# A change to a kernel

A Trainium2 kernel in raw Bass. Each change is traced through the code before it is run; then its result is given, and at the end why.

## The inputs

From the reference program:

~~~python
D_MODEL = 1024
BATCH = 1
SEQ = 512
DEPTH = 2
HEAD_DIM = 64
ROT_DIM = HEAD_DIM // 4
ROPE_THETA = 500000.0
A_GROUPS = ((128, 1), (512, 4), (2048, 16))
A_HEADS = 8
B_HEADS = D_MODEL // (2 * HEAD_DIM)
D_FF = ((8 * D_MODEL // 3 + 255) // 256) * 256
CONV_WIDTH = 3
Q_BLOCK = 128
N_A_LAYERS = DEPTH // 2
N_B_LAYERS = DEPTH - N_A_LAYERS
NORM_EPS = 1e-6
SUBLN_EPS = 1e-5
NEG_INF = -1e30
kernel_name = "yoco_dilated_diffattn_convffn_block"
~~~

The reference program's inputs, by name, type and shape:

~~~text
x: float32 [1, 512, 1024]
c: float32 [1, 1024]
positions: int32 [1, 512]
mod_mix_w: float32 [2, 1024, 3072]
mod_mix_b: float32 [2, 3072]
mod_ffn_w: float32 [2, 1024, 3072]
mod_ffn_b: float32 [2, 3072]
norm_pre_mix: float32 [2, 1024]
norm_post_mix: float32 [2, 1024]
norm_pre_ffn: float32 [2, 1024]
norm_post_ffn: float32 [2, 1024]
ffn_w_gate: float32 [2, 1024, 2816]
ffn_w_up: float32 [2, 1024, 2816]
ffn_conv_w: float32 [2, 3, 2816]
ffn_conv_b: float32 [2, 2816]
ffn_w_down: float32 [2, 2816, 1024]
a_w_qkv: float32 [1, 1024, 4608]
a_w_o: float32 [1, 512, 1024]
kv_norm: float32 [1024]
kv_mod_w: float32 [1024, 2048]
kv_mod_b: float32 [2048]
b_w_k: float32 [1024, 1024]
b_w_v: float32 [1024, 1024]
b_w_q: float32 [1, 1024, 1024]
b_lambda_q1: float32 [1, 64]
b_lambda_k1: float32 [1, 64]
b_lambda_q2: float32 [1, 64]
b_lambda_k2: float32 [1, 64]
b_subln: float32 [1, 128]
b_w_o: float32 [1, 1024, 1024]
~~~

## The kernel

This version passes the check below. Parts that the changes do not touch are left out, as marked.

~~~python
import math
from contextlib import ExitStack
import numpy as np
import concourse.bass as bass
from concourse import mybir
F32 = mybir.dt.float32
F32R = mybir.dt.float32r
BF16 = mybir.dt.bfloat16
I32 = mybir.dt.int32
ALU = mybir.AluOpType
ACT = mybir.ActivationFunctionType
AX = mybir.AxisListType
P = 128
HEAD_DIM = 64
# ... lines 15 to 27 left out
        self.stream, self.k, self.step, self.before = stream, k, step, before
# ... lines 29 to 39 left out
    def done(self, sig, ahead=0):
        return self._number(sig, ahead, 1)
# ... lines 42 to 47 left out
    def passed(self, stream, events=1):
        self.n[stream] = self.n.get(stream, 0) + events
# ... lines 50 to 68 left out
            c.n[s] = self.start.get(s, 0) + self.turns * v
        c.turn, c.per = None, {}
        return False
def yoco_trunk(nc, x, c, positions, mod_mix_w, mod_mix_b, mod_ffn_w, mod_ffn_b,
               norm_pre_mix, norm_post_mix, norm_pre_ffn, norm_post_ffn,
               ffn_w_gate, ffn_w_up, ffn_conv_w, ffn_conv_b, ffn_w_down,
               a_w_qkv, a_w_o, kv_norm, kv_mod_w, kv_mod_b, b_w_k, b_w_v,
               b_w_q, b_lambda_q1, b_lambda_k1, b_lambda_q2, b_lambda_k2, b_subln, b_w_o, out):
    _, T, D = x.shape
    FF = ffn_w_gate.shape[2]
    DT = D // P
    FT = FF // P
    NT = T // P
    A_INNER = a_w_o.shape[1]
    PAIRS = A_INNER // P
    HEADS_B = b_w_q.shape[2] // P
    PAIRS_0 = 20
    PAIRS_LATE = 8
    LAG = 2
    SPREADS = (8, 10)
    WARM, WARM_START, WARM_SUMS = 12, 8, 12
    assert (T, D, NT) == (512, 1024, CLASSES) and FT == 22 and PAIRS == 4 and HEADS_B == 8
    MIX, FFN, KV = (0, 3 * DT), (6 * DT, 9 * DT), 12 * DT
    NMOD = 14 * DT
    C_ROW, PRE_MIX, POST_MIX, PRE_FFN, POST_FFN, KVN = 0, DT, 3 * DT, 5 * DT, 7 * DT, 9 * DT
    NVEC = 10 * DT
    CONV = 4 * FT
    with ExitStack() as ctx:
        def sb(name, shape, dt=F32, where=ctx):
            return where.enter_context(nc.sbuf_tensor(name, shape, dt))
        x_tok = sb("x_tok", [P, NT, D])
        raw = sb("raw", [P, 3, 1024])
        whi = sb("whi", [P, 3, 1024], F32R)
        wlo = sb("wlo", [P, 3, 1024], F32R)
        with ExitStack() as odd_mem:
            qk_odd = [sb(name, [P, T], F32R, odd_mem) for name in ("qhi2", "qlo2", "khi2", "klo2")]
        with ExitStack() as last_mem:
            last_row_b = sb("last_row_b", [P, 2, D], F32R, last_mem)
        mraw = sb("mraw", [P, 2, DT // 2, 2 * P])
        macc = sb("macc", [P, DT, P])
        identf = sb("identf", [P, P])
        onesf = sb("onesf", [P, P])
# ... lines 111 to 127 left out
        tmp = sb("tmp", [P, 4, T])
# ... lines 129 to 185 left out
        osb1 = tmp[:, 2, :].rearrange("p (n d) -> p n d", n=NT)
        oraw = tmp[:, 3, :].rearrange("p (n d) -> p n d", n=NT)
# ... lines 188 to 205 left out
        ps = pb("ps", [P, 8, T])
# ... lines 207 to 231 left out
        acc_free = signal("acc_free", "bank", 3)
        t_ready = signal("t_ready", "tjob")
        t_free = signal("t_free", "tjob", 2)
        m_landed = signal("m_landed", "mod", 2, 16)
        m_summed = signal("m_summed", "mod", before=2)
        s_ready = signal("s_ready", "group")
# ... lines 238 to 240 left out
        b_pv = signal("b_pv", "group")
# ... lines 242 to 276 left out
        full_front = signal("full_front", "norm")
# ... lines 278 to 280 left out
        n_ready = signal("n_ready", "norm")
# ... lines 282 to 329 left out
        def score_banks(head, group):
            return (2, 3) if (head + group) % 2 == 0 else (4, 7)
        def unit_cols(n):
            first = P if n == 1 else 0
            return slice(first, first + (n + 1) * P)
# ... lines 335 to 345 left out
        def tile_cols(j):
            return slice(j * P, (j + 1) * P)
# ... lines 348 to 355 left out
        def _(sp):
            at = Count(sp)
            def load(src, cols=P):
                sp.wait_ge(*at.done(lo_ready, -3))
                k = src.shape[1]
                dst = raw[:, at.at("chunk", 3), 0:k * cols].rearrange("p (k n) -> p k n", n=cols)
# ... lines 362 to 368 left out
            def columns(w, start, cols=P):
                return w[:, bass.ds(start, cols)].rearrange("(k p) n -> p k n", p=P)
# ... lines 371 to 375 left out
            def load_values(g, n):
                sp.wait_ge(*at.done(lo_ready, -3))
                first, cols = (g * 3 + 2) * A_INNER, value_cols(g)
                src = a_w_qkv[0][2 * n * P:(2 * n + 2) * P, first:first + cols]
                sp.dma_start(raw[:, at.at("chunk", 3), 0:2 * cols].rearrange("p (k n) -> p k n", n=cols),
# ... lines 381 to 412 left out
            def load_ffn(layer):
                def gate_up(ft):
                    load(columns(ffn_w_gate[layer], ft * P))
                    load(columns(ffn_w_up[layer], ft * P))
                for ft in range(FT):
                    gate_up(ft)
# ... lines 419 to 446 left out
        def _(pe):
            at = Count(pe)
            def product(out_, w, rhs_hi, rhs_lo, first, last):
                slot, cols = w
                pe.matmul(out_, whi[:, slot, cols], rhs_hi, start=first, stop=False)
                pe.matmul(out_, whi[:, slot, cols], rhs_lo, start=False, stop=False)
                return pe.matmul(out_, wlo[:, slot, cols], rhs_hi, start=False, stop=last)
            def project(rhs, k0, k1, ksteps=DT, first=True, last=True, stride=P, col0=0, done=True, open_=True):
                bank = acc[at.at("bank", 3)]
                slot = at.at("chunk", 3)
                if open_:
                    if first:
                        pe.wait_ge(*at.done(acc_free, -3))
                    pe.wait_ge(*at.done(lo_ready))
                for k in range(k0, k1):
                    mm = product(bank[:], (slot, slice(k * stride + col0, k * stride + col0 + P)), rhs[0](k), rhs[1](k),
# ... lines 463 to 484 left out
            def mod_columns(n0, n):
                pe.wait_ge(*at.done(m_summed, -1))
                columns_of([macc[:, n0 + j, :] for j in range(n)])
# ... lines 488 to 492 left out
            def spread_gain(diag):
                pe.wait_ge(*at.done(diag_ready))
                at.passed("diag")
                bank = job()
                job_done(pe.matmul(bank, onesf[:], diag, start=True, stop=True))
            def token_products(hi, lo, slot, t, k, first, last):
                return row_products(hi, lo, whi[:, slot, :], wlo[:, slot, :], t, k, first, last)
            def row_products(hi, lo, row_hi, row_lo, t, k, first, last):
                for n, (part, w) in enumerate(((hi, row_hi), (hi, row_lo), (lo, row_hi))):
                    for half in range(2):
                        mm = pe.matmul(ps[:, 2 * t + half, :], part[:, k, tile_cols(t)], w[:, half * 512:half * 512 + 512],
                                       start=(first and n == 0), stop=(last and n == 2))
                return mm
            def enter(h, buffers):
                banks, slots = [], []
                for b in range(3):
                    pe.wait_ge(*at.done(acc_free, b - 3))
                    banks.append(acc[(at.n.get("bank", 0) + b) % 3])
                    slots.append((at.n.get("chunk", 0) + b) % 3)
                hi, lo = h
                for half in range(2):
                    cols = slice(2 * P * half, 2 * P * half + 2 * P)
                    for b in range(3):
                        if half == 0:
                            pe.wait_ge(*at.done(lo_ready, b))
                        for k in range(DT):
                            if b == 0 and k == 0:
                                pe.wait_ge(*at.done(n_half, half))
                            if b == 0 and k == DT // 2:
                                pe.wait_ge(*at.done(n_ready, half))
                            mm = product(banks[b][:, cols], (slots[b], slice(k * P, (k + 1) * P)), hi(k)[:, cols], lo(k)[:, cols],
                                         k == 0, k == DT - 1)
                        if half == 0 and b == 1:
                            turn_x(2, buffers)
                            turn_x(3, buffers)
                        if half:
                            mm.then_inc(*at.here(chunk_used, b))
                at.passed("norm", 2)
                at.passed("tok", NT)
                at.passed("tokx", NT)
                at.passed("chunk", 3)
                at.passed("bank", 3)
            def turn_x(t, buffers, norms=1):
                banks = turned_banks(t // 2, norms)
                src = scaled_tile(buffers, t)
                pe.wait_ge(*at.done(u_ready, t | 1))
                pe.wait_ge(*at.done(y_summed, t | 1))
                pe.wait_ge(*at.done(x_rms, t))
                for k in range(DT):
                    col = (k % 2) * 2 * P + (t % 2) * P
                    ins = pe.transpose(ps[:, banks[k // 2], col:col + P], src[:, tile_cols(k)], identf[:])
                ins.then_inc(*at.here(x_turned, t))
            def token_stage(hi, lo, kt, diags=None, gated=False, norms=True, turn_last=None, lead=1):
                def operands(k, b=0):
                    if gated:
                        pe.wait_ge(*at.done(g_ready, k))
                    pe.wait_ge(*at.done(lo_ready, b))
                def spreads():
                    if turn_last is not None:
                        turn_last()
                    for diag in diags or ():
                        spread_gain(diag)
                    pe.wait_ge(*at.done(t_free, -2))
                    pe.wait_ge(*at.done(t_free, -1))
                for b in range(3):
                    pe.wait_ge(*at.done(acc_free, -1 - b))
                for k in range(lead):
                    operands(k, k)
                    for t in (0, 1):
                        token_products(hi, lo, (at.n["chunk"] + k) % 3, t, k, k == 0, False)
                spreads()
                for k in range(kt - 3):
                    if k >= lead:
                        operands(k)
                    for t in range(2 if k < lead else 0, NT):
                        mm = token_products(hi, lo, at.at("chunk", 3), t, k, k == 0, False)
                    mm.then_inc(*at.here(chunk_used))
                    at.passed("chunk")
                slots = [(at.n["chunk"] + b) % 3 for b in range(3)]
                for t in range(NT):
                    for b in range(3):
                        if t == 0:
                            operands(kt - 3 + b, b)
                        mm = token_products(hi, lo, slots[b], t, kt - 3 + b, kt == 3 and b == 0, b == 2)
                        if t == NT - 1:
                            mm.then_inc(*at.here(chunk_used, b))
                            if b < 2 and norms:
                                turn_x(b, buffers_ffn, 2)
                    if t < NT - 1:
                        mm.then_inc(*at.here(y_done))
# ... lines 583 to 618 left out
            def values_chunk(g, c, between=None):
                pe.wait_ge(*at.done(lo_ready))
                slot = at.at("chunk", 3)
                if g == 0 and c in (0, 2):
                    for k in (2 * c, 2 * c + 1):
                        pe.wait_ge(*at.done(h_ready, k))
                        w = slice(k % 2 * value_cols(g), (k % 2 + 1) * value_cols(g))
# ... lines 626 to 633 left out
                for t in range(NT):
# ... lines 635 to 640 left out
                    for k in (2 * c, 2 * c + 1):
                        w = slice(k % 2 * value_cols(g), (k % 2 + 1) * value_cols(g))
# ... lines 643 to 651 left out
            def pair_columns(first, n):
                at.passed("mod", 2 * n)
# ... lines 654 to 677 left out
            def part(half):
# ... lines 679 to 684 left out
                for k in range(half * DT // 2, (half + 1) * DT // 2):
                    mm = product(bank, (slot, slice(k * P, (k + 1) * P)), h[0](k), h[1](k), k == 0, k == DT - 1)
# ... lines 687 to 696 left out
            def values(pair, p, back, ahead=0):
# ... lines 698 to 705 left out
                for e in range(6):
                    for hh in range(2):
                        rows_ = slice(hh * HEAD_DIM, (hh + 1) * HEAD_DIM)
                        cols = slice(pair * P + hh * HEAD_DIM, pair * P + (hh + 1) * HEAD_DIM)
                        tile = (e - 2 if e > 1 else 4 + e) if hh else e
                        v = vA[:, 0, tile, cols] if tile < 4 else vA[:, tile - 3, p, cols]
                        mm = pe.matmul(out_of_class(pair, p)[rows_, :], v, probT[:, hh, tile_cols(e)], start=(e == 0), stop=(e == 5))
                mm.then_inc(*at.here(pv_ready, ahead + p))
            def attend_pair(proj, pair):
                def group_scores(hh, g, cls, passes):
                    r = slice(hh * HEAD_DIM, (hh + 1) * HEAD_DIM)
                    for n in passes:
                        q, k = ((qhi, khi0), (qhi, klo0), (qlo, khi0))[n]
                        keys = slice(0, T) if g == 0 else tile_cols(cls)
# ... lines 720 to 746 left out
                def last_values(p, ks=range(DT)):
                    if p:
                        pe.wait_ge(*at.done(v_out, p - 1 - NT))
                    else:
                        pe.wait_ge(*at.done(lo_ready, ks[0] // 4))
                        pe.wait_ge(*at.done(lo_ready, ks[-1] // 4))
                    for k in ks:
                        slot = (at.n["chunk"] + k // 4) % 3
                        w = slice(k % 4 * 2 * P, (k % 4 + 1) * 2 * P)
# ... lines 756 to 759 left out
                    if p < NT - 1 and ks[-1] == DT - 1:
# ... lines 761 to 794 left out
                else:
# ... lines 796 to 825 left out
                    for diag in (tmp[:, 2, :], tmp[:, 3, :]):
                        spread_gain(diag)
# ... lines 828 to 860 left out
                    if k == PAIRS - 2:
                        turn_x(0, buffers_a)
                        turn_x(1, buffers_a)
                    products(3, k).then_inc(*at.here(chunk_used, k))
                at.passed("ojob", PAIRS + 1)
                at.passed("chunk", PAIRS)
                pe.wait_ge(*at.done(u_ready, 2))
                keep_warm(WARM, ps[:, 4, :])
            output_of_a()
            def late_columns():
                pe.wait_ge(*at.done(m_summed, -1))
                for j, sum_ in enumerate([macc[:, j, :] for j in range(4)] + [macc_late[:, j, :] for j in range(2 * PAIRS_LATE - 4)]):
                    ins = pe.matmul(ps[:, 3, j:j + 1], sum_, onesf[:, 0:1], start=True, stop=True)
                ins.then_inc(*at.here(late_ready))
            def ffn(pairs, norms, buffers):
                h = tiles(hhi, hlo)
                enter(h, buffers)
                for n in range(2 * FT):
                    if n > 2:
                        project(h, 0, DT)
                    ft = n // 2
                    if n % 2 == 0:
                        if LAG <= ft < pairs + LAG:
                            at.passed("mod", 2)
                            mod_columns(2 * ((ft - LAG) % 4), 2)
                        if ft in SPREADS:
                            spread_gain(tmp[:, 3, :])
                if pairs == PAIRS_0:
                    at.passed("mod", 2 * PAIRS_LATE)
                token_stage(ghi, glo, FT, gated=True, norms=norms)
                at.passed("ff", FT)
            ffn(PAIRS_0, True, buffers_a)
            def values_b(g, c, ts):
                slot = at.at("chunk", 3) if g or c == 3 else (at.n["chunk"] + c) % 3
                for t in ts:
                    if g and c == 0:
                        pe.wait_ge(*at.done(v_out, t - NT))
                    for k in (2 * c, 2 * c + 1):
                        w = slice(k % 2 * T, k % 2 * T + T)
                        for n, (a, b) in enumerate(((khi, whi), (khi, wlo), (klo, whi))):
                            mm = pe.matmul(ps[:, V_BANKS[t], :], a[:, k, tile_cols(t)], b[:, slot, w], start=(k == 0 and n == 0), stop=(k == DT - 1 and n == 2))
                    if c == DT // 2 - 1 and t < NT - 1:
                        mm.then_inc(*at.here(v_ready))
                        at.passed("vtok")
                return mm
            def part_of_b(kind, half):
                hi, lo = (khi, klo) if kind else (hhi, hlo)
                bank = ps[:, at.at("abank", 2), :]
# ... lines 909 to 912 left out
                for k in range(half * DT // 2, (half + 1) * DT // 2):
                    mm = product(bank, (slot, slice(k * P, (k + 1) * P)), hi[:, k, :], lo[:, k, :], k == 0, k == DT - 1)
# ... lines 915 to 918 left out
            def enter_b():
# ... lines 920 to 945 left out
                for diag in (tmp[:, 0, :], tmp[:, 1, :]):
                    spread_gain(diag)
# ... lines 948 to 966 left out
            def scores_b(head, group):
                if group == 0:
                    pe.wait_ge(*at.done(qk_lo, 2 * head + 1))
                if head or group == 2:
                    pe.wait_ge(*at.done(b_maxed, 4 * head + (-2, -1, 1)[group]))
                qh, ql, kh, kl = qk_odd if head % 2 else qk_even
                banks = score_banks(head, group)
                for n in GROUPS[group]:
                    for i, (q, k) in enumerate(((qh, kh), (qh, kl), (ql, kh))):
                        for comp in range(2):
                            r = slice(comp * HEAD_DIM, (comp + 1) * HEAD_DIM)
                            mm = pe.matmul(ps[:, banks[comp], unit_cols(n)], q[r, tile_cols(n)], k[r, 0:(n + 1) * P],
                                           start=(i == 0 and n == GROUPS[group][0]), stop=(i == 2), skip_group_check=True)
                mm.then_inc(*at.here(s_ready))
                at.passed("group")
            def turn_b(head, group):
                pe.wait_ge(*at.done(b_read, -1))
                pe.wait_ge(*at.done(joined, 4 * head + GROUPS[group][-1]))
                src = prob1[:, (head + group) % 2, 0, :]
                for e in range(3 if group < 2 else 4):
# ... lines 987 to 996 left out
            def values_of(head, group, jobs=1):
                pe.wait_ge(*at.done(b_read, -jobs))
                if head or group:
                    pe.wait_ge(*at.done(b_out, 4 * head + GROUPS[group][0] - 1))
                for j, n in enumerate(GROUPS[group]):
                    first = unit_cols(n).start // P
                    for e in range(n + 1):
                        mm = pe.matmul(ps[:, 6, tile_cols(j)], aprobT[:, (head + group) % 2, tile_cols(first + e)], vB[:, head, e, :],
                                       start=(e == 0), stop=(e == n))
                mm.then_inc(*at.here(b_pv, 3 * head + group - at.n["group"]))
            def lead_of_b(t, half, ks):
                slots = [(at.n["chunk"] + k) % 3 for k in range(3)]
                for k in ks:
                    pe.wait_ge(*at.done(lo_ready, k))
                    hi, lo = row_of_b(k, slots)
                    cols = slice(half * T, half * T + T)
                    for n, (part, w) in enumerate(((ohi1, hi), (ohi1, lo), (olo1, hi))):
                        mm = pe.matmul(ps[:, 2 * t + half, :], part[:, k, tile_cols(t)], w[:, cols], start=(k == 0 and n == 0), stop=(k == 7 and n == 2))
                return mm
            def fill(head, quarter):
                if head < HEADS_B - 2 or head == HEADS_B - 2 and quarter < 2:
                    part_of_b(quarter // 2, quarter % 2)
                elif head == HEADS_B - 2:
                    pe.wait_ge(*at.done(pair_free, quarter - 4))
                    lead_of_b(0, quarter - 2, (0, 1))
                elif quarter == 0:
                    for k in (2, 3):
                        for half in range(2):
                            lead_of_b(0, half, (k,))
                elif quarter == 1:
                    for k in (4, 5):
                        for half in range(2):
                            lead_of_b(0, half, (k,))
                else:
                    if quarter == 2:
                        pe.wait_ge(*at.done(b_maxed, 4 * head + 2))
                    for half in range(2):
                        lead_of_b(1, half, (0, 1) if quarter == 2 else (2, 3))
            enter_b()
            for head in range(HEADS_B):
                scores_b(head, 0)
                if head:
                    values_of(head - 1, 2)
                fill(head, 0)
                scores_b(head, 1)
                turn_b(head, 0)
                fill(head, 1)
                if head:
                    turn_out_b(head - 1)
                scores_b(head, 2)
                fill(head, 2)
                values_of(head, 0, 2 if head else 1)
                turn_b(head, 1)
                fill(head, 3)
                values_of(head, 1)
                turn_b(head, 2)
            def output_of_b():
                slots = [(at.n["chunk"] + k) % 3 for k in range(3)]
                def products(t, k):
                    return row_products(ohi1, olo1, *row_of_b(k, slots), t, k, k == 0, k == HEADS_B - 1)
                for half in range(2):
                    lead_of_b(1, half, (4, 5))
                values_of(HEADS_B - 1, 2)
                for t in (0, 1):
                    for half in range(2):
                        lead_of_b(t, half, (6,))
# ... lines 1063 to 1088 left out
        def _(act):
# ... lines 1090 to 1108 left out
            def spread_gain(half):
                bank = job_ready()
                job_read(act.activation(gb[:, half * T:half * T + T], bank, ACT.Copy))
            def junk(j):
                return tmp[:, 2 * j:2 * j + 2, :].rearrange("p a n -> p (a n)")
            def token_stage(kt, buffers, norms, split_ahead=0, rows_apart=False):
# ... lines 1115 to 1123 left out
                def square_last_y():
                    act.wait_ge(*at.done(chunk_used, 2 - split[0]))
                    act.wait_ge(*at.done(y_summed, NT - 2))
                    act.activation(tmp[:, 0, :], ps[:, 6, :], ACT.Square, scale=D ** -0.5,
                                   accum_out=Y_SUM[:, NT - 1:NT]).then_inc(*at.here(y_half))
                    act.wait_ge(*at.done(u_half))
                    act.activation(tmp[:, 1, :], ps[:, 7, :], ACT.Square, scale=D ** -0.5,
                                   accum_out=Y_SECOND).then_inc(*at.here(y_summed, NT - 1))
                    at.passed("yhalf")
                def square_y(t):
                    act.wait_ge(*(at.done(chunk_used, 2 - split[0]) if t == NT - 1 else at.done(y_done, t)))
                    if t:
                        act.wait_ge(*at.done(y_summed, t - 1))
                    act.activation(junk(0), token_bank(t).rearrange("p a n -> p (a n)"), ACT.Square, scale=D ** -0.5,
                                   accum_out=Y_SUM[:, t:t + 1]).then_inc(*at.here(y_summed, t))
                def square_x(t):
                    act.wait_ge(*at.done(x_new, t))
                    if t:
                        act.wait_ge(*at.done(x_summed, t - 1))
                    act.activation(junk(1), x_tok[:, t, :], ACT.Square, scale=D ** -0.5,
                                   accum_out=X_SUM[:, t:t + 1]).then_inc(*at.here(x_summed, t))
                def fronts(pair, norm, ahead=0):
                    pre, shift = norm[1:]
                    act.wait_ge(*at.done(x_turned, 2 * pair + 1))
                    act.wait_ge(*at.done(n_ready, ahead - 2))
                    slot = (at.n.get("norm", 0) + ahead) % 2
                    for k in range(DT // 2):
                        ins = act.activation(full[:, slot, k, :], ps[:, turned_banks(pair, len(norms))[k // 2], k % 2 * 2 * P:k % 2 * 2 * P + 2 * P], ACT.Identity,
                                             scale=presc[:, pre * DT + k:pre * DT + k + 1], bias=modc[:, shift + k:shift + k + 1])
                    ins.then_inc(*at.here(full_front, ahead))
                def heads(pair, norm):
                    hi, slot = norm[0], at.n.get("norm", 0) % 2
                    for half, made in enumerate((full_front, full_back)):
                        act.wait_ge(*at.done(made))
                        ks = slice(half * DT // 2, (half + 1) * DT // 2)
                        act.activation(hi[:, ks, pair * 2 * P:(pair + 1) * 2 * P], full[:, slot, ks, :], ACT.Copy).then_inc(*at.here(n_hi))
                        at.passed("nhi")
                    at.passed("norm")
                if not norms:
                    for t in range(NT - 1):
                        square_y(t)
                    square_last_y()
                else:
                    square_y(0)
                    square_y(1)
                    square_x(0)
                    square_x(1)
                    if rows_apart:
                        fronts(0, norms[0])
                        heads(0, norms[0])
                        square_y(2)
                        square_x(2)
                        for _ in range(3):
                            split_next()
                        square_last_y()
# ... lines 1179 to 1238 left out
            def h_head(k, whole):
                gain, shift = presc[:, k:k + 1], modc[:, MIX[0] + k:MIX[0] + k + 1]
                act.wait_ge(*at.done(m_known, k // 4))
                if whole:
                    act.wait_ge(*at.done(h_ready, k - 3))
                    act.activation(tmp[:, k % 3, :], z0[:, k, :], ACT.Identity, scale=gain, bias=shift)
# ... lines 1245 to 1300 left out
            def attend_pair(proj, pair):
# ... lines 1302 to 1341 left out
                else:
# ... lines 1343 to 1387 left out
                    spread_gain(0)
                    spread_gain(1)
# ... lines 1390 to 1404 left out
            def ffn(layer, pairs):
                def feature_tile(ft):
                    base = layer * CONV
                    act.wait_ge(*at.done(chunk_used))
                    act.activation(tmp[:, 0, :], acc[at.at("bank", 3)], ACT.Identity,
                                   bias=convc[:, base + 3 * FT + ft:base + 3 * FT + ft + 1],
                                   scale=convc[:, base + 2 * FT + ft:base + 2 * FT + ft + 1]).then_inc(*at.here(tap_ready))
                    at.passed("chunk")
                    split_head()
                    act.wait_ge(*at.done(acc_free))
                    act.activation(tmp[:, 1, :], tmp[:, 0, :], ACT.Gelu_apprx_tanh).then_inc(*at.here(gelu_ready))
                    act.wait_ge(*at.done(acc_free, 1))
                    act.activation(ghi[:, ft, :], tmp[:, 2, :], ACT.Copy).then_inc(*at.here(g_hi))
# ... lines 1418 to 1421 left out
                    if LAG <= ft < pairs + LAG:
                        at.passed("tjob")
                    if ft in SPREADS:
                        spread_gain(SPREADS.index(ft))
                act.preload_act_table(ACT.Gelu_apprx_tanh)
                for ft in range(FT):
                    feature_tile(ft)
                    if layer == 0 and ft in (12, 13):
                        table = (cosT, sinT)[ft - 12]
                        act.activation(by_class(tmp[:, 3, :]), classed(table[:]), ACT.Copy).then_inc(*at.here(table_natural))
                        act.wait_ge(*at.done(table_natural))
                        act.activation(table[:], tmp[:, 3, :], ACT.Copy).then_inc(*at.here(table_natural, 1))
# ... lines 1434 to 1452 left out
                act.activation(dst[:], qkB1[:, kind, :], ACT.Copy, **(dict() if kind else dict(scale=SCORE_SCALE))).then_inc(*at.here(qk_hi))
                at.passed("bqk")
            def exp_b(head, n):
                group = 0 if n < 2 else n - 1
                act.wait_ge(*at.done(b_maxed, 4 * head + n))
                for comp in range(2):
                    src = prob1[:, (head + group) % 2, comp, unit_cols(n)]
                    ins = act.activation(src, src, ACT.Exp, scale=-1.0, bias=nmaxB[:, n, comp:comp + 1], accum_out=den[:, n, comp:comp + 1])
                ins.then_inc(*at.here(b_exped, 4 * head + n))
            def read_turned_b(head, group):
                act.wait_ge(*at.done(b_turned))
                if 3 * head + group >= 2:
                    act.wait_ge(*at.done(b_pv, 3 * head + group - 2))
                cols = slice(0, 3 * P if group < 2 else 4 * P)
                act.activation(aprobT[:, (head + group) % 2, cols], ps[:, 5, cols], ACT.Copy).then_inc(*at.here(b_read))
                at.passed("bjob")
            def out_b(head, group):
                act.wait_ge(*at.done(b_pv, 3 * head + group))
                for j, n in enumerate(GROUPS[group]):
                    act.activation(oraw[:, n, :], ps[:, 6, tile_cols(j)], ACT.Copy, scale=rden[:, n, 0:1]).then_inc(*at.here(b_out, 4 * head + n))
                for n in GROUPS[group]:
                    act.wait_ge(*at.done(b_out, 4 * head + n))
                    act.activation(squares, oraw[:, n, :], ACT.Square, accum_out=osum[:, 0, n:n + 1]).then_inc(*at.here(o_square, 4 * head + n))
                    act.wait_ge(*at.done(o_square, 4 * head + n))
            def norm_b(head, n):
                act.wait_ge(*at.done(o_rms, 4 * head + n))
                act.activation(osb1[:, n, :], oraw[:, n, :], ACT.Copy, scale=osum[:, 2, n:n + 1]).then_inc(*at.here(o_normed, 4 * head + n))
            def head_of_out(head):
                act.wait_ge(*at.done(b_turned))
                act.activation(ohi1[:, head, :], ps[:, 5, :], ACT.Copy, scale=small[:, SUBG:SUBG + 1]).then_inc(*at.here(s_chain))
                at.passed("schain")
                at.passed("bjob")
            def split_row(k):
                at.passed("chunk")
                slot = (at.n["chunk"] + 2) % 3
                act.wait_ge(*at.done(w_landed, 2))
                act.activation(row_of_b(k, ())[0], raw[:, slot, :], ACT.Copy).then_inc(*at.here(hi_ready, 2))
            for c in range(DT // 2):
                values_of_b(0, c)
            spread_gain(0)
            spread_gain(1)
            chunk()
            head_of(1, 0)
            chunk()
            head_of(0, 0)
            for c in range(DT // 2):
                values_of_b(1, c)
            for head in range(HEADS_B):
                exp_b(head, 0)
                exp_b(head, 1)
                if head:
                    out_b(head - 1, 2)
                if head < HEADS_B - 1:
                    chunk()
                else:
                    split_row(5)
                read_turned_b(head, 0)
                if head:
                    norm_b(head - 1, 3)
                if head < HEADS_B - 1:
                    head_of(1, head + 1)
                exp_b(head, 2)
                if head:
                    head_of_out(head - 1)
                if head < HEADS_B - 1:
                    chunk()
                exp_b(head, 3)
                out_b(head, 0)
                read_turned_b(head, 1)
                if head < HEADS_B - 1:
                    head_of(0, head + 1)
                if head == HEADS_B - 2:
                    split_row(3)
                    split_row(4)
                if head == HEADS_B - 1:
                    split_row(6)
                norm_b(head, 0)
                norm_b(head, 1)
                out_b(head, 1)
                read_turned_b(head, 2)
                norm_b(head, 2)
            out_b(HEADS_B - 1, 2)
            norm_b(HEADS_B - 1, 3)
            split_row(7)
            head_of_out(HEADS_B - 1)
            at.passed("unit1", 4 * HEADS_B)
            token_stage(HEADS_B, buffers_b, [(hhi, 4, FFN[1])], split_ahead=HEADS_B - 3, rows_apart=True)
            ffn(1, 4)
            token_stage(FT, buffers_ffn, [])
        @block.vector
        def _(dve):
            at = Count(dve)
            def chain(ins):
                ins.then_inc(*at.here(v_chain))
                dve.wait_ge(*at.done(v_chain))
                at.passed("vchain")
            def split_rest(ahead=2):
                slot = (at.n.get("chunk", 0) + ahead) % 3
                dve.wait_ge(*at.done(hi_ready, ahead))
                head = whi[:, slot, :].bitcast(F32)
                dve.tensor_tensor(wlo[:, slot, :], raw[:, slot, :], head, ALU.subtract).then_inc(*at.here(lo_ready, ahead))
            def job_ready():
                dve.wait_ge(*at.done(t_ready))
# ... lines 1556 to 1571 left out
            def token_stage(kt, buffers, norms, late=None, split_ahead=0, rows_apart=False):
# ... lines 1573 to 1583 left out
                def gained_last():
                    first, second = slice(0, T), slice(T, 2 * T)
# ... lines 1586 to 1588 left out
                    dve.wait_ge(*at.done(y_half))
                    dve.tensor_tensor(u[:, 1, first], ps[:, 6, :], gb[:, first], ALU.mult).then_inc(*at.here(u_ready, NT - 1))
                    at.passed("yhalf")
                def gained(t):
                    dve.wait_ge(*at.done(y_summed, t))
                    if t >= 2:
                        dve.wait_ge(*at.done(x_new, t - 2))
                    dve.tensor_tensor(u[:, t % 2, :], token_bank(t).rearrange("p a n -> p (a n)"), gb[:], ALU.mult).then_inc(*at.here(u_ready, t))
                def added(t):
                    dve.wait_ge(*at.done(u_ready, t))
                    dve.wait_ge(*at.done(y_rms, t))
                    dve.scalar_tensor_tensor(x_tok[:, t, :], u[:, t % 2, :], Y_RMS[:, t:t + 1], x_tok[:, t, :],
                                             ALU.mult, ALU.add).then_inc(*at.here(x_new, t))
                def scaled_x(t):
                    dve.wait_ge(*at.done(x_root, t))
                    dve.tensor_scalar(scaled_tile(buffers, t), x_tok[:, t, :], X_RMS[:, t:t + 1], None, ALU.mult).then_inc(*at.here(x_rms, t))
                def backs(pair, norm, ahead=0):
                    pre, shift = norm[2:]
                    dve.wait_ge(*at.done(x_turned, 2 * pair + 1))
                    dve.wait_ge(*at.done(n_ready, ahead - 2))
                    slot = (at.n.get("norm", 0) + ahead) % 2
                    for k in range(DT // 2, DT):
                        ins = dve.tensor_scalar(full[:, slot, k, :], ps[:, turned_banks(pair, len(norms))[k // 2], k % 2 * 2 * P:k % 2 * 2 * P + 2 * P],
                                                presc[:, pre * DT + k:pre * DT + k + 1], modc[:, shift + k:shift + k + 1],
                                                ALU.mult, ALU.add)
                    ins.then_inc(*at.here(full_back, ahead))
                def rests(pair, norm):
                    hi, lo = norm[:2]
                    slot = at.n.get("norm", 0) % 2
                    for half in range(2):
                        dve.wait_ge(*at.done(n_hi))
                        at.passed("nhi")
                        if half:
                            dve.wait_ge(*at.done(full_back))
                        ks, cols = slice(half * DT // 2, (half + 1) * DT // 2), slice(pair * 2 * P, (pair + 1) * 2 * P)
                        dve.tensor_tensor(lo[:, ks, cols], full[:, slot, ks, :], hi[:, ks, cols].bitcast(F32),
                                          ALU.subtract).then_inc(*at.here(n_ready if half else n_half))
                    at.passed("norm")
                dve.wait_ge(*at.done(t_free, -2))
                dve.wait_ge(*at.done(t_free, -1))
                if not norms:
                    for t in range(NT - 1):
                        gained(t)
                        added(t)
                    gained_last()
                    added(NT - 1)
                else:
                    gained(0)
                    added(0)
                    gained(1)
                    added(1)
                    scaled_x(0)
                    scaled_x(1)
                    if rows_apart:
                        backs(0, norms[0])
                        rests(0, norms[0])
# ... lines 1645 to 1687 left out
            def mod_columns(col, n):
                bank = job_ready()
                job_read(dve.tensor_tensor(modc[:, bass.ds(col, n)], bank[:, 0:n], bcol[:, bass.ds(col, n)], ALU.add))
            def mod_half(sums, pair, half):
                sum_ = sums[:, 2 * pair:2 * pair + 2, :].rearrange("p a n -> p (a n)")
                slot = at.at("mod", 2)
# ... lines 1694 to 1705 left out
                at.passed("mod")
# ... lines 1707 to 1761 left out
            diffs = tmp[:, 3, 0:P].bitcast(I32)
# ... lines 1763 to 1804 left out
            def h_rest(k, whole):
                if not whole:
# ... lines 1807 to 1810 left out
                    chain(dve.tensor_scalar(tmp[:, k % 3, :], z0[:, k, :], gain, shift, ALU.mult, ALU.add))
                dve.wait_ge(*at.done(h_hi, k))
                dve.tensor_tensor(hlo[:, k, :], tmp[:, k % 3, :], hhi[:, k, :].bitcast(F32), ALU.subtract).then_inc(*at.here(h_ready, k))
# ... lines 1814 to 1837 left out
            def rope(dst, bank, free, ahead=0):
                part, whole = tmp[:, 0, :], tmp[:, 1, :]
# ... lines 1840 to 1863 left out
            def pair_columns(first, n):
                mod_columns(mod_column(first), 2 * n)
# ... lines 1866 to 1886 left out
            def attend_pair(proj, pair):
# ... lines 1888 to 1945 left out
                else:
# ... lines 1947 to 1969 left out
                    gain_diagonal(0, 0, tmp[:, 2, :])
                    gain_diagonal(0, 1, tmp[:, 3, :])
# ... lines 1972 to 1989 left out
            def ffn(layer, pairs, start, gain):
                def tap(t, ft):
                    col = layer * CONV + t * FT + ft
                    return convc[:, col:col + 1]
                def feature_tile(ft):
                    bank = acc[at.at("bank", 3)]
                    dve.wait_ge(*at.done(tap_ready))
                    for t, shift in ((1, 1), (0, 2)):
                        conv = tmp[:, 0, shift:T]
                        ins = dve.scalar_tensor_tensor(conv, bank[:, 0:T - shift], tap(t, ft), conv, ALU.mult, ALU.add)
                        if t:
                            chain(ins)
                    ins.then_inc(*at.here(acc_free))
# ... lines 2003 to 2006 left out
                    if LAG <= ft < pairs + LAG:
                        mod_columns(start(ft - LAG), 2)
                    if ft < pairs:
                        mod_half(macc, ft % 4, 0)
                    dve.wait_ge(*at.done(gelu_ready))
                    dve.wait_ge(*at.done(chunk_used))
                    if ft:
                        dve.wait_ge(*at.done(g_ready, -1))
                    dve.tensor_tensor(tmp[:, 2, :], bank, tmp[:, 1, :], ALU.mult).then_inc(*at.here(acc_free))
# ... lines 2016 to 2018 left out
                    if ft < pairs:
                        mod_half(macc, ft % 4, 1)
                    dve.wait_ge(*at.done(g_hi))
                    dve.tensor_tensor(glo[:, ft, :], tmp[:, 2, :], ghi[:, ft, :].bitcast(F32), ALU.subtract).then_inc(*at.here(g_ready))
                    at.passed("ff")
                    if ft == SPREADS[0] - 1:
# ... lines 2025 to 2027 left out
                        gain_diagonal(gain, 0, tmp[:, 3, :])
                    if ft == SPREADS[0]:
                        dve.wait_ge(*at.done(t_ready))
                        gain_diagonal(gain, 1, tmp[:, 3, :])
                    if ft in SPREADS:
                        at.passed("tjob")
                for ft in range(FT):
                    feature_tile(ft)
# ... lines 2036 to 2057 left out
            def maxima_b(head, n):
                group = 0 if n < 2 else n - 1
                if n != 1:
                    dve.wait_ge(*at.done(s_ready))
                    at.passed("group")
                for comp, bank in enumerate(score_banks(head, group)):
                    ins = dve.tensor_tensor_reduce(prob1[:, (head + group) % 2, comp, unit_cols(n)], ps[:, bank, unit_cols(n)],
                                                   causal[:, (3 - n) * P:T], -1.0, 3e38, ALU.add, ALU.min, nmaxB[:, n, comp:comp + 1])
                ins.then_inc(*at.here(b_maxed, 4 * head + n))
            def join_b(head, n):
                group = 0 if n < 2 else n - 1
# ... lines 2069 to 2073 left out
                one, two = (prob1[:, (head + group) % 2, comp, unit_cols(n)] for comp in range(2))
# ... lines 2075 to 2080 left out
            def split_row(k):
                at.passed("chunk")
                slot = (at.n["chunk"] + 2) % 3
                dve.wait_ge(*at.done(hi_ready, 2))
                hi, lo = row_of_b(k, ())
                dve.tensor_tensor(lo, raw[:, slot, :], hi.bitcast(F32), ALU.subtract).then_inc(*at.here(lo_ready, 2))
            gain_diagonal(2, 0, tmp[:, 0, :])
            gain_diagonal(2, 1, tmp[:, 1, :])
# ... lines 2089 to 2097 left out
            for head in range(HEADS_B):
# ... lines 2099 to 2104 left out
                else:
                    split_row(4)
                    split_row(5)
# ... lines 2108 to 2121 left out
                if head >= HEADS_B - 2:
                    split_row(3 if head == HEADS_B - 2 else 6)
            split_row(7)
# ... lines 2125 to 2132 left out
        def _(pool):
# ... lines 2134 to 2138 left out
            def select(ap, pattern, base, per_partition, fill, compare=ALU.is_ge):
                return pool.affine_select(out=ap, in_=ap, compare_op=compare, fill=fill, base=base,
# ... lines 2141 to 2145 left out
            pool.iota(tmp[:, 3, 0:P].bitcast(I32), pattern=[[-1, P]], base=P, channel_multiplier=1).then_inc(*at.here(diffs_ready))
# ... lines 2147 to 2164 left out
            def token_stage(norms, halves, order):
                def of_y(t):
                    pool.wait_ge(*at.done(y_summed, t))
                    rms(Y_RMS, Y_SUM, slice(t, t + 1), Y_SECOND if halves and t == NT - 1 else None).then_inc(*at.here(y_rms, t))
                def of_x(t):
                    pool.wait_ge(*at.done(x_summed, t))
                    rms(X_RMS, X_SUM, slice(t, t + 1)).then_inc(*at.here(x_root, t))
# ... lines 2172 to 2179 left out
            rms(X_RMS, X_SUM, slice(0, NT)).then_inc(*at.here(x_scale))
            def fetch_mod(w, col, half):
                pool.wait_ge(*at.done(m_summed, -2))
                src = w[half * DT // 2 * P:(half + 1) * DT // 2 * P, bass.ds(col, 2 * P)].rearrange("(k p) n -> p k n", p=P)
                pool.dma_start(mraw[:, at.at("mod", 2)], src).then_inc(*at.here(m_landed))
                at.passed("mod")
# ... lines 2186 to 2193 left out
            def ffn(layer):
# ... lines 2195 to 2199 left out
                pairs = 4 if layer else PAIRS_0
                fetch_pair(0)
                for ft in range(FT):
                    at.passed("bank", 2)
                    if ft + 1 < pairs:
                        fetch_pair(ft + 1)
# ... lines 2206 to 2241 left out
~~~

## The check

Each version is built for the chip and then run in the instruction-level simulator with its race detector on. The run must end, and the outputs must be finite and agree with the reference within bounds. A version can fail by a data race, a semaphore race, a deadlock, NaN or inf, wrong values, a read of memory that it has not written, or a refusal by the build. The simulator fills memory that was never written with NaN and refuses most reads of bytes that still belong to an earlier tile.

## Change 1, to the kernel above

~~~diff
--- before.py
+++ after.py
@@ -87,6 +87,7 @@
     LAG = 2
     SPREADS = (8, 10)
     WARM, WARM_START, WARM_SUMS = 12, 8, 12
+    FRONT = 5
     assert (T, D, NT) == (512, 1024, CLASSES) and FT == 22 and PAIRS == 4 and HEADS_B == 8
     MIX, FFN, KV = (0, 3 * DT), (6 * DT, 9 * DT), 12 * DT
     NMOD = 14 * DT
@@ -518,7 +519,7 @@
                         for k in range(DT):
                             if b == 0 and k == 0:
                                 pe.wait_ge(*at.done(n_half, half))
-                            if b == 0 and k == DT // 2:
+                            if b == 0 and k == FRONT:
                                 pe.wait_ge(*at.done(n_ready, half))
                             mm = product(banks[b][:, cols], (slots[b], slice(k * P, (k + 1) * P)), hi(k)[:, cols], lo(k)[:, cols],
                                          k == 0, k == DT - 1)
@@ -1147,7 +1148,7 @@
                     act.wait_ge(*at.done(x_turned, 2 * pair + 1))
                     act.wait_ge(*at.done(n_ready, ahead - 2))
                     slot = (at.n.get("norm", 0) + ahead) % 2
-                    for k in range(DT // 2):
+                    for k in range(FRONT):
                         ins = act.activation(full[:, slot, k, :], ps[:, turned_banks(pair, len(norms))[k // 2], k % 2 * 2 * P:k % 2 * 2 * P + 2 * P], ACT.Identity,
                                              scale=presc[:, pre * DT + k:pre * DT + k + 1], bias=modc[:, shift + k:shift + k + 1])
                     ins.then_inc(*at.here(full_front, ahead))
@@ -1155,7 +1156,7 @@
                     hi, slot = norm[0], at.n.get("norm", 0) % 2
                     for half, made in enumerate((full_front, full_back)):
                         act.wait_ge(*at.done(made))
-                        ks = slice(half * DT // 2, (half + 1) * DT // 2)
+                        ks = slice(FRONT, DT) if half else slice(0, FRONT)
                         act.activation(hi[:, ks, pair * 2 * P:(pair + 1) * 2 * P], full[:, slot, ks, :], ACT.Copy).then_inc(*at.here(n_hi))
                         at.passed("nhi")
                     at.passed("norm")
@@ -1607,7 +1608,7 @@
                     dve.wait_ge(*at.done(x_turned, 2 * pair + 1))
                     dve.wait_ge(*at.done(n_ready, ahead - 2))
                     slot = (at.n.get("norm", 0) + ahead) % 2
-                    for k in range(DT // 2, DT):
+                    for k in range(FRONT, DT):
                         ins = dve.tensor_scalar(full[:, slot, k, :], ps[:, turned_banks(pair, len(norms))[k // 2], k % 2 * 2 * P:k % 2 * 2 * P + 2 * P],
                                                 presc[:, pre * DT + k:pre * DT + k + 1], modc[:, shift + k:shift + k + 1],
                                                 ALU.mult, ALU.add)
@@ -1620,7 +1621,7 @@
                         at.passed("nhi")
                         if half:
                             dve.wait_ge(*at.done(full_back))
-                        ks, cols = slice(half * DT // 2, (half + 1) * DT // 2), slice(pair * 2 * P, (pair + 1) * 2 * P)
+                        ks, cols = slice(FRONT, DT) if half else slice(0, FRONT), slice(pair * 2 * P, (pair + 1) * 2 * P)
                         dve.tensor_tensor(lo[:, ks, cols], full[:, slot, ks, :], hi[:, ks, cols].bitcast(F32),
                                           ALU.subtract).then_inc(*at.here(n_ready if half else n_half))
                     at.passed("norm")
~~~

### Trace

1. Hunks in diff order.
 - `FRONT = 5` is a new integer in `yoco_trunk`.
 - `enter` (PE): the `n_ready` wait moves from k == 4 to k == 5.
 - `fronts` (ACT): k runs 0..4 instead of 0..3. It reads the turned banks of `ps`, writes `full`, and increments `full_front`.
 - `heads` (ACT): the `hi` slices become 0:5 and 5:8, with `n_hi` for each.
 - `backs` (DVE): k runs 5..7 instead of 4..7. It reads turned banks, writes `full`, and increments `full_back`.
 - `rests` (DVE): the `lo` slices become 0:5 and 5:8, signalling `n_half` and `n_ready`.

2. Name and shapes. `FRONT` is bound in the enclosing function before every closure runs. DT = 1024 / 128 = 8, so 0:5 and 5:8 cover all eight tiles once. Destination and source in `heads` are [128, 5, 256], then [128, 3, 256]; `rests` slices `lo`, `full` and `hi` with the same `ks`. Shapes agree, and no buffer grows.

3. Does PE read a tile too early in `enter`? For half 0, b = 0 it waits `n_half` at k = 0. That increment is on the `lo` subtraction of tiles 0..4, which followed `n_hi` of tiles 0..4. At k = 5 it waits `n_ready`, raised by the subtraction of 5..7. At b = 1 and b = 2 both waits have already passed. Products k = 4 and k = 5 therefore each have their own signal. Closed by `if b == 0 and k == FRONT`.

4. Does `full[:, slot, 4, :]`, which changed writer from DVE to ACT, have a proper reader order? The last ACT instruction, k = 4, carries `full_front`. `heads` waits `full_front` before copying 0:5, and `rests` waits `n_hi` before reading `full` 0:5. The second half waits `full_back` on both ACT and DVE. Slot reuse is held by `at.done(n_ready, ahead - 2)` in both makers. No race in SBUF.

5. Semaphore counts: still one `full_front`, one `full_back`, two `n_hi`, one `n_half` and one `n_ready` per pair. In `fronts` the loop bound changes which instruction is last; in `backs` the last is still k = 7. No wait value moves and no new wait cycle appears.

6. PSUM banks. `ps` is [P, 8, T] of fp32 with T = 512, so one middle index is 2048 bytes, one bank. `turn_x` writes tile k into `banks[k // 2]` at column (k % 2) * 256 + (t % 2) * 128. Tiles 0,1 are in entry 0; 2,3 in entry 1; 4,5 in entry 2; 6,7 in entry 3.
 - Before: ACT read k = 0..3, entries 0 and 1; DVE read k = 4..7, entries 2 and 3. The banks were disjoint.
 - After: ACT reads k = 0..4, entries 0,0,1,1,2; DVE reads k = 5..7, entries 2,3,3.
 Entry 2 now has two readers: ACT on columns 0:256 and DVE on columns 256:512, both over 128 partitions and so all four quadrants.

7. Does anything order those two reads? `fronts` waits `x_turned` (2 * pair + 1) and `n_ready` (ahead - 2); `backs` waits the same two. Both engines are released by the same PE increment. Neither `full_front` nor `full_back` stands between ACT's k = 4 and DVE's k = 5; they are raised after the reads and first waited in `heads` and `rests`. ACT reaches entry 2 on its fifth instruction and DVE on its first, so they may often miss each other in time, but ACT and DVE start independently and no semaphore keeps them apart.

8. Is a read against a read harmless? The Trainium skill's PSUM page says any two different engines on the same bank and quadrant collide, ScalarE read with VectorE read included and at disjoint columns too, and asks for a semaphore guard by bank and quadrant. The surrounding code respects this: `gained(t)` waits `y_summed` of t before reading the bank ACT squared, though its own operands do not need that sum, and the last tile uses `y_half` so that DVE reads bank 6 after ACT has finished it, while ACT goes on to bank 7. The new split at an odd tile breaks that separation.

9. Other places. The definition of `turned_banks` is left out, but both engines index the same list with k // 2 = 2, so they name the same bank whatever it holds. `enter_b` is partly left out; `n_half` now covers more tiles than before, so a consumer waiting for tiles 0..3 stays covered. Operand kinds are unchanged: a PSUM source with [P, 1] scale and bias on each engine.

10. Weighing. The arithmetic, `full` and the signals hold. The fault is the unordered ACT and DVE access to the bank of tiles 4 and 5, for every pair that goes through `fronts` and `backs`, first met in the first token stage that makes a norm. Values would probably be correct in a simulator that did not check banks; the residual doubt is whether the detector judges by ordering or by actual overlap. The forecast is a PSUM bank conflict reported as a data race.

Verdict before the run: it fails with a data race (chance of passing: 12 in 100).

### Result

The version failed with a data race.

~~~text
PsumBankConflict: PSUM bank conflict (core 0): Activation READ(ps) and the earlier DVE READ(ps) both use PSUM bank 2, partitions 0-31, and nothing orders them: the earlier instruction is DVE instruction #550 and engine Activation is only synchronized with DVE instructions through #546.
Prior Instruction I-10947 : DVE TensorScalarPtr wait:S[n_ready]>=0 out=[dt.float32@a_h_set+1280:[[4096, 128], [1, 256]]] in=[dt.float32@ps_set+1280:[[4096, 128], [1, 256]], dt.float32@presc_set+13:[[40, 128], [1, 1]], dt.float32@modc_set+53:[[112, 128], [1, 1]]] op0=AluOpType.mult reverse0=False op1=AluOpType.add reverse1=False apply_transpose=False is_tensor_scalar_addr=False is_scalar_tensor_tensor=False is_tensor_tensor_scan=False negate_second_output=False 
Current Instruction I-8503 : ACT Activation out=[dt.float32@a_h_set+1024:[[4096, 128], [1, 256]]] in=[dt.float32@ps_set+1024:[[4096, 128], [1, 256]], dt.float32@modc_set+52:[[112, 128], [1, 1]], dt.float32@presc_set+12:[[40, 128], [1, 1]], 0] func=ActivationFunctionType.Identity  update:S[full_front]++1
~~~

## Trying a fix

Steps 6 and 7 found it: DVE #550 reads `ps_set+1280` (k = 5) and Activation reads `ps_set+1024` (k = 4), both in bank 2. A repair must give each bank one reader; an even split above four also covers repeated norms, which one wait would not.

~~~diff
--- before.py
+++ after.py
@@ -88,5 +88,5 @@
     SPREADS = (8, 10)
     WARM, WARM_START, WARM_SUMS = 12, 8, 12
-    FRONT = 5
+    FRONT = 6
     assert (T, D, NT) == (512, 1024, CLASSES) and FT == 22 and PAIRS == 4 and HEADS_B == 8
     MIX, FFN, KV = (0, 3 * DT), (6 * DT, 9 * DT), 12 * DT
~~~

With six tiles, ACT reads entries 0 to 2 of `turned_banks` and DVE only entry 3, so no bank is shared. The larger ACT share and the later split of `enter` stay, and all slices follow `FRONT`. No count moves. The risk lies in left-out code: a later user of entry 2 that waits for DVE's read alone, or a consumer tied to `DT // 2`. Waits on `n_ready` cover both engines, so a pass is likely. Chance of passing: 86 in 100.

The patched version passed the check.

The run confirms that a split at 6 leaves no unordered access to a shared bank; the patched version was not run on a chip. The patch cures the fault but gives up the 5/3 division: ACT now takes six tiles and DVE two. "A repair must give each bank one reader" is too strong, since semaphores ordering the two reads would also do. That one wait would not cover repeated norms is not shown either: a wait written in `fronts` or `backs` runs at every call. That no bank is shared with six tiles rests on `turned_banks`, whose definition is left out; the passing run bears it out.

## Why change 1 failed

The rule comes from the Trainium skill's PSUM page and from the message: accesses by two engines to one bank and quadrant have to be ordered, read against read and disjoint columns included. Before the change the split at `DT // 2` = 4 was even, so no turned bank was read by both makers and the shared waits were enough.

On a chip the fault would show if the reads overlapped in time: the page reports that overlapping ACT and DVE reads of one bank and quadrant raised `PSUM_COLLISION`, and that colliding readers mostly got wrong data. This kernel was not run on a chip.

The trace in hindsight. The forecast was right. Steps 6 and 7 decided it and hold.

Step 8's "while ACT goes on to bank 7" rests partly on left-out lines, since ACT first waits `u_half`, whose increment is not printed. Step 9 rightly notes that the definition of `turned_banks` is left out; the message puts entry 2 in bank 2 here.

The doubt in step 10 is settled: the checker judges by ordering, as "nothing orders them" says. Step 10's "first token stage that makes a norm" fits `S[n_ready]>=0` and the `FFN[0]` shift. The patched version, which differs only in `FRONT = 6`, passed, so the other edits of the change stand with an even split.

To carry over. When a loop over tiles in PSUM is divided between ScalarE and VectorE, convert the split index to a bank with the code's own formula (here `k // 2`) and check that the two engines never use the same quadrant of one bank without a semaphore ordering them, even if both only read disjoint columns.
